# A change to a kernel

A Trainium2 kernel in Tile for eight cores. Each change is traced through the code before it is run; then its result is given, and at the end why.

## The inputs

From the reference program:

~~~python
D_MODEL = 2048
BATCH = 1
SEQ = 256
DEPTH = 2
CHUNK = 64
Q_BLOCK = 128
N_A = DEPTH // 2
N_B = DEPTH - N_A
RWKV_HEAD = 64
RWKV_HEADS = D_MODEL // RWKV_HEAD
DECAY_LORA = max(32, int(round(1.8 * D_MODEL ** 0.5 / 32)) * 32)
AAA_LORA = max(32, int(round(1.8 * D_MODEL ** 0.5 / 32)) * 32)
GN_EPS = 64e-5
DIFF_HEADS = D_MODEL // 256
DIFF_HEAD_DIM = D_MODEL // DIFF_HEADS // 2
SUBLN_EPS = 1e-5
DEEPNORM_ALPHA = (2.0 * DEPTH) ** 0.25
DEEPNORM_BETA = (8.0 * DEPTH) ** -0.25
LN_EPS = 1e-5
DEPTH_2 = 1
N_META = 16
POOL_WIDTH = D_MODEL // 2
POOL_WINDOWS = (2, 4, 8, 16)
N_POOL_GROUPS = len(POOL_WINDOWS)
POOL_GROUP_DIM = POOL_WIDTH // N_POOL_GROUPS
CONV_WIDTH = D_MODEL // 2
CONV_KERNEL = 31
D_FF = 4 * D_MODEL
IN_COLS = POOL_WIDTH + 2 * CONV_WIDTH + 2 * D_MODEL
RMS_EPS = 1e-6
_drawn_inputs = setup_float32
def setup_float32(seed=0):
    out = dict(first_inputs(seed))
    for name, value in second_inputs(seed + 1).items():
        if name != "x":
            out[name + "_2"] = value
    return out
def setup_float32(seed=0):
    import zlib
    import numpy as np
    out = dict(_drawn_inputs(seed))
    spreads = {}
    factors = {'a_mu_lora': 5.28,
     'a_w1': 8.0,
     'a_w2': 8.0,
     'a_k_k': 7.893,
     'a_k_a': 5.662,
     'a_gn_g': 5.921,
     'a_gn_b': 22.965,
     'b_lambda': 8.0,
     'b_subln_g': 7.82,
     'ln_b': 3.906,
     'b_dw_2': 3.358,
     'conv_ln_b_2': 6.52}
    for name, (base, spread) in spreads.items():
        noise = np.random.default_rng([zlib.crc32(name.encode()), seed]).standard_normal(out[name].shape)
        drawn = base * np.exp(spread * noise) if base else spread * noise
        out[name] = __import__('jax').numpy.asarray(drawn.astype(out[name].dtype))
    for name, factor in factors.items():
        out[name] = (out[name] * factor).astype(out[name].dtype)
    return out
def setup_inputs():
    return {k: jnp.asarray(v).astype(jnp.bfloat16) for k, v in setup_float32(0).items()}
~~~

## The kernel

This version passes the check below. Parts that the changes do not touch are left out, as marked.

~~~python
import math
import ml_dtypes
import numpy as np
import concourse.bass as bass
from concourse import mybir
A = mybir.ActivationFunctionType
O = mybir.AluOpType
X = mybir.AxisListType.X
BF = mybir.dt.bfloat16
F32 = mybir.dt.float32
R8 = ("core_a", "core_b", "hbm")
G8 = [list(range(8))]
ALPHA = 4.0 ** 0.25
LAM0 = 0.8 - 0.6 * math.exp(-0.3)
KC = 38.8
EM = math.exp(-0.5)
def input_shard_spec():
    last = (None, None, R8)
    return {
        "a_w_in": (None, None, None, R8),
        "a_w0": (None, R8), "a_w2": last, "a_a0": (None, R8), "a_a2": last,
        "a_k_k": (None, R8), "a_k_a": (None, R8), "a_r_k": (None, R8, None),
        "a_gn_g": (None, R8), "a_gn_b": (None, R8), "a_w_out": (None, R8, None),
        "w_k_shared": (None, R8), "w_v_shared": (None, R8),
        "b_w_out": (None, R8, None), "w_pool_out_2": last, "w_dw_2": last, "b_dw_2": (None, R8),
        "w_conv_out_2": last, "conv_ln_g_2": (None, R8), "conv_ln_b_2": (None, R8), "w_o_2": (None, R8, None), "w_up_2": last,
        "w_down_2": (None, R8, None),
    }
def _masks():
    t = np.arange(128)
    r, c = t[:, None], t[None, :]
    m = []
    m.append((r == c))
    m.append((r > c) & (r // 16 == c // 16))
    for b in (16, 32, 64):
        m.append((r // (2 * b) == c // (2 * b)) & (r // b > c // b))
    m.append((r < c) & (r // 16 == c // 16))
    m.append(r < c)
    m.append(r <= c)
    m.append(-1.0 * (r <= c))
    m.append((r // 64 == c // 64))
    m.append(np.full((128, 128), 1.0 / 2048))
    m.append(np.full((128, 128), 1.0 / 1024))
    m.append(np.full((128, 128), 1.0 / 256))
    hm = np.zeros((128, 128))
    for j in range(2):
        for q in range(2):
            hm[64 * q:64 * q + 64, j * 4 + 2 * j + q] = 1.0
    m.append(hm)
    return np.concatenate([np.asarray(a, np.float32) for a in m], 1)
def _percore():
# ... lines 52 to 65 left out
def kernel(tc, ins, outs):
    nc = tc.nc
    V, S, P, T, D = nc.vector, nc.scalar, nc.gpsimd, nc.tensor, nc.sync
# ... lines 69 to 72 left out
    HX = (0, 1)
    with tc.sbuf_pool(name="wp", bufs=1) as wp, tc.sbuf_pool(name="kp", bufs=1) as kp, \
# ... lines 75 to 78 left out
        def ps(shape, dt=F32):
            return pp.tile(shape, dt, name="ps", tag="ps")
        NB = dict(xs=2, Mo0=2, Mo1=2, Mo2=2, RB=2, KA=2, RK=2, gat=2, sb=2, f=2, sga=2, dc=2, oy=2, m_=2, zf=2, aT=2,
                  xg=2, e_=2, gs2=2, os=2)
        def tmp(shape, dt=BF, tag=None, bufs=None):
            return cur["tp"].tile(shape, dt, name=tag, tag=tag, bufs=bufs or NB.get(tag, 1))
        def mm(out, l, r, a=True, z=True):
            T.matmul(out, lhsT=l, rhs=r, start=a, stop=z)
        def tt(e, out, a, b, op):
            e.tensor_tensor(out=out, in0=a, in1=b, op=op)
        def ts(e, out, a, s1, op0, s2=None, op1=None):
            if op1 is None:
                e.tensor_scalar(out=out, in0=a, scalar1=s1, scalar2=None, op0=op0)
            else:
                e.tensor_scalar(out=out, in0=a, scalar1=s1, scalar2=s2, op0=op0, op1=op1)
        def act(out, in_, f, **k):
            S.activation(out=out, in_=in_, func=f, **k)
        def kpv(ap):
            return ap.rearrange("(k p) c -> p k c", p=128)
        def pkv(ap):
            return ap.rearrange("(p k) c -> p k c", p=128)
        def wload(t, src, n, dim=1):
            st = t.shape[1] // n
            for i in range(n):
                D.dma_start(out=t[:, i * st:(i + 1) * st, :], in_=src[:, i * st:(i + 1) * st, :])
        xt = wp.tile([128, 2, 2048], BF, name="xt", tag="xt")
        xr = ins["x"][0].rearrange("(a p) c -> p a c", p=128)
        D.dma_start(out=xt[:, 0, :], in_=xr[:, 0, :])
        D.dma_start(out=xt[:, 1, :], in_=xr[:, 1, :])
        mk = kp.tile([128, 14, 128], BF, name="mk")
        md = masks_d[:, :].rearrange("p (m c) -> p m c", c=128)
        P.dma_start(out=mk[:, 0, :], in_=md[:, 0, :])
        (I_, MD, MO16, MO32, MO64, MDT, MS, MI, MIN, BLK, O2048, O1024, O256, HM) = [mk[:, i, :] for i in range(14)]
        MOFF = [MO16, MO32, MO64]
        rows = kp.tile([128, 2, 128], BF, name="rows")
        V.memset(rows[:], 0.0)
        rowe = kp.tile([16, 128], BF, name="rowe")
        V.memset(rowe[:], 0.0)
        own = {}
        r0 = 0
        for k in ("a_w0", "a_a0", "a_k_k", "a_k_a", "a_r_k"):
            src = ins[k][0].flatten() if k == "a_r_k" else ins[k][0]
            P.dma_start(out=rowe[r0:r0 + 2, :], in_=src.rearrange("(r c) -> r c", c=128))
            own[k] = r0
            r0 += 2
        for k in ("conv_ln_g_2", "conv_ln_b_2"):
            P.dma_start(out=rowe[r0:r0 + 1, :], in_=ins[k][:, :])
            r0 += 1
        bdr = kp.tile([1, 128], BF, name="bdr")
        P.dma_start(out=bdr[:], in_=ins["b_dw_2"][:, :])
        mub = kp.tile([128, 6, 16], BF, name="mub")
        S.dma_start(out=mub[:, 0:4, :], in_=ins["a_mu_proj"][0].rearrange("s (p k) -> p s k", k=16))
        S.dma_start(out=mub[:, 4:6, :], in_=ins["a_mu_lora"][0].rearrange("s (p k) -> p s k", k=16))
        lora = wp.tile([128, 4, 16, 96], BF, name="lora", tag="lora")
        w1, a1, w1m = lora[:, 0], lora[:, 1], lora[:, 2:4]
        D.dma_start(out=w1, in_=pkv(ins["a_w1"][0]))
        D.dma_start(out=a1, in_=pkv(ins["a_a1"][0]))
        w2 = wp.tile([96, 256], BF, name="w2")
        a2 = wp.tile([96, 256], BF, name="a2")
        w32a = wp.tile([128, 4, 16, 256], BF, name="w32a", tag="w32a")
        wload(w32a[:, 1], pkv(ins["a_w_in"][0][1]), 2)
        D.dma_start(out=w2[:], in_=ins["a_w2"][0])
        D.dma_start(out=a2[:], in_=ins["a_a2"][0])
        wload(w32a[:, 0], pkv(ins["a_w_in"][0][0]), 2)
        P.dma_start(out=mk[:, 1:, :], in_=md[:, 1:, :])
        for i in (2, 3):
            wload(w32a[:, i], pkv(ins["a_w_in"][0][i]), 2)
        gnb = tmp([128, 2, 256], BF, "gnb")
        P.dma_start(out=gnb[:, 0, :], in_=ins["a_gn_g"][:, :].to_broadcast([128, 256]))
        P.dma_start(out=gnb[:, 1, :], in_=ins["a_gn_b"][:, :].to_broadcast([128, 256]))
        mt = tmp([16, 2048], BF, "Mo")
        P.dma_start(out=mt[:], in_=ins["meta_2"][:, :])
        wo1 = wp.tile([128, 2, 2048], BF, name="wo1", tag="wo")
        wload(wo1, kpv(ins["a_w_out"][0]), 2)
        core = kp.tile([128, 640], F32, name="core")
        D.dma_start(out=core[:], in_=core_d[bass.ds(pid_s, 1), :, :].rearrange("o p c -> p (o c)"))
        full = {}
        fr = [0, 0]
        for k, sl, src, n in (("ln_g0", 0, ins["ln_g"][0], 16), ("ln_b0", 0, ins["ln_b"][0], 16),
                              ("ln_g1", 0, ins["ln_g"][1], 16), ("ln_b1", 0, ins["ln_b"][1], 16),
                              ("g_pre", 0, ins["g_pre_mix_2"][0], 16), ("g_post", 0, ins["g_post_mix_2"][0], 16),
                              ("g_pml", 0, ins["g_pre_mlp_2"][0], 16), ("g_pom", 0, ins["g_post_mlp_2"][0], 16),
                              ("dw", 1, ins["w_dw_2"][0].flatten(), 31), ("subln", 1, ins["b_subln_g"][0], 2), ("pscale", 1, ins["pool_scale_2"][0], 8),
                              ("lam", 1, ins["b_lambda"][0].flatten(), 4)):
            D.dma_start(out=rows[fr[sl]:fr[sl] + n, sl, :], in_=src.rearrange("(r c) -> r c", c=128))
            full[k] = (sl, fr[sl], n)
            fr[sl] += n
        wo2 = wp.tile([128, 2, 2048], BF, name="wo2", tag="lora")
        wload(wo2, kpv(ins["b_w_out"][0]), 2)
        wgp = wp.tile([128, 2, 8, 256], BF, name="wgp", tag="xt")
        wgr, wpo = wgp[:, 0], wgp[:, 1]
        D.dma_start(out=wgr, in_=ins["w_pool_grp_2"][0].rearrange("g c d -> (g c) d").rearrange("(k p) d -> p k d", p=128))
        D.dma_start(out=wpo, in_=kpv(ins["w_pool_out_2"][0]))
        cst = kp.tile([128, 6], F32, name="cst")
# ... lines 173 to 175 left out
        ones32 = kp.tile([128, 128], F32, name="ones32")
        V.memset(ones32[:], 1.0)
        o2k32 = kp.tile([128, 128], F32, name="o2k32")
        V.memset(o2k32[:], 1.0 / 2048)
        muf = kp.tile([128, 6, 16], F32, name="muf")
        V.tensor_copy(muf[:], mub[:])
        xw = wp.tile([128, 16, 514], BF, name="xw", tag="w32b")
        xT, xx = xw[:, :, 0:258], xw[:, :, 258:514]
        V.memset(xT[:, :, 0:2], 0.0)
        xsb = wp.tile([128, 4, 16, 256], BF, name="xsb", tag="big")
        for h in HX:
            for b in range(2):
                pt = ps([128, 8, 128], BF)
                for i in range(8):
                    k = b * 8 + i
                    T.transpose(pt[:, i, :], xt[:, h, k::16], I_)
                o = xT[:, b * 8:b * 8 + 8, 2 + 128 * h:130 + 128 * h]
                if b:
                    act(o, pt[:], A.Copy)
                else:
                    V.tensor_copy(o, pt[:])
        vE = kp.tile([128, 16], F32, name="vE")
        pt = ps([128, 16], BF)
        T.transpose(pt[:], rowe[:], mk[0:16, 0, 0:16])
        V.tensor_copy(vE[:], pt[:])
        def own_c(k, j):
            return vE[:, own[k] + j:own[k] + j + 1]
        def sig(out, in_ap, shape, bias=None, tag="sgc"):
            c = tmp(shape, F32, tag)
            if bias is None:
                ts(V, c[:], in_ap, -40.0, O.max)
            else:
                for j in range(2):
                    ts(V, c[:, j], in_ap[j], bias[j], O.add, -40.0, O.max)
            act(c[:], c[:], A.Exp, scale=-1.0)
            act(c[:], c[:], A.Ln, bias=1.0)
            act(out, c[:], A.Exp, scale=-1.0)
        for i, w in enumerate((w1, a1)):
            tt(P, w1m[:, i], w, mub[:, 4 + i, :].unsqueeze(2).to_broadcast([128, 16, 96]), O.mult)
        x_ = xT[:, :, 2:258]
# ... lines 216 to 218 left out
        um0 = kp.tile([128, 16, 16], BF, name="um0")
        def meta_prep():
            mss = tmp([16, 2], F32, "mss")
            junk = tmp([16, 1024], BF, "AR")
            for i in range(2):
                act(junk[:], mt[:, i * 1024:(i + 1) * 1024], A.Square, accum_out=mss[:, i:i + 1])
            tt(V, mss[:, 0:1], mss[:, 0:1], mss[:, 1:2], O.add)
            act(mss[:, 0:1], mss[:, 0:1], A.Ln, scale=1.0 / 2048, bias=EPS6[0:16])
            act(mss[:, 0:1], mss[:, 0:1], A.Exp, scale=-0.5)
            ts(V, mt[:], mt[:], mss[:, 0:1], O.mult)
            pt = ps([128, 16, 16], BF)
            for k in range(16):
                T.transpose(pt[:, k, :], mt[:, k * 128:(k + 1) * 128], mk[0:16, 0, 0:16])
            act(um0[:], pt[:], A.Copy)
        xs = {}
        def mix(i):
            m_ = xsb[:, i]
            for k in range(16):
                if i < 2:
                    ts(V, m_[:, k, :], xx[:, k, :], muf[:, i, k:k + 1], O.mult)
                else:
                    act(m_[:, k, :], xx[:, k, :], A.Copy, scale=muf[:, i, k:k + 1])
            for b in range(2):
                sl = slice(8 * b, 8 * b + 8)
                tt(P if i == 3 and b else V, m_[:, sl, :], m_[:, sl, :], x_[:, sl, :], O.add)
            return m_
        xs[1] = mix(1)
        pl = [ps([96, 256]) for _ in range(2)]
        for i, w in enumerate((w1, a1)):
            for k in range(16):
                mm(pl[i][:], w[:, k, :], x_[:, k, :], k == 0, False)
            for k in range(16):
                mm(pl[i][:], w1m[:, i, k, :], xx[:, k, :], False, k == 15)
        th = tmp([96, 256], F32, "Z")
        ts(V, th[:], pl[0][:], -20.0, O.max)
        act(th[:], th[:], A.Exp, scale=-2.0)
        act(th[:], th[:], A.Ln, bias=1.0)
        act(th[:], th[:], A.Exp, scale=-1.0)
        thb = tmp([96, 2, 256], BF, "yo", 2)
        ts(V, thb[:, 0, :], th[:], 2.0, O.mult, -1.0, O.add)
        act(thb[:, 1, :], pl[1][:], A.Copy)
        pz = [[ps([128, 256]) for j in range(2)] for _ in range(2)]
        for i, w in enumerate((w2, a2)):
            for j in range(2):
                mm(pz[i][j][:], w[:, j * 128:(j + 1) * 128], thb[:, i, :])
        sg = tmp([128, 2, 256], F32, "sgd")
        sig(sg[:], [p[:] for p in pz[0]], [128, 2, 256], [own_c("a_w0", j) for j in range(2)])
        aa = tmp([128, 2, 256], F32, "aa")
        sig(aa[:], [p[:] for p in pz[1]], [128, 2, 256], [own_c("a_a0", j) for j in range(2)])
        cs = tmp([128, 2, 256], F32, "cs")
        for j in range(2):
            for h in HX:
                hs = slice(128 * h, 128 * h + 128)
                V.tensor_tensor_scan(out=cs[:, j, hs], data0=ones32[:], data1=sg[:, j, hs], initial=0.0, op0=O.mult, op1=O.add)
        tt(V, sg[:], cs[:], sg[:], O.subtract)
        pe = tmp([128, 2], F32, "pe")
        act(pe[:], cs[:, :, 127], A.Exp, scale=-EM)
        pex = tmp([128, 2, 256], F32, "pex")
        act(pex[:], sg[:], A.Exp, scale=-EM, bias=CKC)
        piv = tmp([128, 2, 256], F32, "piv")
        act(piv[:], cs[:], A.Exp, scale=EM, bias=CNKC)
        act(cs[:], cs[:], A.Exp, scale=-EM, bias=CKC)
        rkb = tmp([128, 2, 4], BF, "rkb")
        for j in range(2):
            ts(V, rkb[:, j, :], HM[:, 4 * j:4 * j + 4], own_c("a_r_k", j), O.mult)
        omka = tmp([128, 2], F32, "omka")
        ts(V, omka[:], vE[:, own["a_k_a"]:own["a_k_a"] + 2], -1.0, O.mult, 1.0, O.add)
        PL = tmp([128, 2, 128], F32, "PL")
        for j in range(2):
            ts(V, PL[:, j], BLK, pe[:, j:j + 1], O.mult)
        def projT(i, m_):
            pj = [ps([128, 256]) for j in range(2)]
            for j in range(2):
                for k in range(16):
                    mm(pj[j][:], w32a[:, i, k, j * 128:(j + 1) * 128], m_[:, k, :], k == 0, k == 15)
            return pj
        xs[0] = mix(0)
        meta_prep()
        pj = projT(1, xs[1])
        kk = tmp([128, 2, 256], F32, "kk")
        kr = tmp([128, 2, 256], BF, "kr")
        for j in range(2):
            ts(V, kk[:, j], pj[j][:], own_c("a_k_k", j), O.mult)
            act(kr[:, j], pj[j][:], A.Copy)
        ksq = tmp([128, 2, 256], BF, "ksq")
        act(ksq[:], kk[:], A.Square)
# ... lines 305 to 308 left out
        ts(V, rn[:], pn[:], 1e-24, O.max)
        act(rn[:], rn[:], A.Ln, scale=float(2 ** 24))
        act(rn[:], rn[:], A.Exp, scale=-0.5, bias=CLN)
        tt(V, kk[:], kk[:], rn[:], O.mult)
        k2 = tmp([128, 2, 256], F32, "k2")
# ... lines 314 to 316 left out
        AR = tmp([128, 2, 2, 256], BF, "AR")
        BT = tmp([128, 2, 256], BF, "BT")
        KT = tmp([128, 2, 256], BF, "KT")
# ... lines 320 to 323 left out
        xs[2] = mix(2)
        xs[3] = mix(3)
        pj = projT(0, xs[0])
# ... lines 327 to 330 left out
        Vt = tmp([128, 2, 4, 64], BF, "Vt")
        B1 = tmp([128, 2, 4, 64], F32, "B1")
        G1 = tmp([128, 2, 4, 64], F32, "G1")
        St = tmp([128, 2, 2, 64], BF, "St")
        yTs = kp.tile([128, 2, 2, 128], BF, name="yTs")
        def vproj():
            bon = tmp([128, 2, 4], F32, "bon")
            for h in HX:
                hs = slice(128 * h, 128 * h + 128)
                pb = ps([128, 4])
                for j in range(2):
                    mm(pb[:], rk[:, j, hs], rkb[:, j, :], j == 0, j == 1)
                V.tensor_copy(bon[:, h], pb[:])
                pj = ps([128, 256])
                for k in range(16):
                    mm(pj[:], xs[2][:, k, hs], w32a[:, 2, k, :], k == 0, k == 15)
                act(Vt[:, h].rearrange("p a b -> p (a b)"), pj[:], A.Copy)
                tt(P, B1[:, h], Vt[:, h], bon[:, h].unsqueeze(2).to_broadcast([128, 4, 64]), O.mult)
                b1f = B1[:, h].rearrange("p a b -> p (a b)")
                tt(P, b1f, b1f, gnb[:, 1, :], O.add)
        def gproj():
            for h in HX:
                hs = slice(128 * h, 128 * h + 128)
                pj = ps([128, 256])
                for k in range(16):
                    mm(pj[:], xs[3][:, k, hs], w32a[:, 3, k, :], k == 0, k == 15)
                gs = tmp([128, 256], F32, "ysq", 2)
                sig(gs[:], pj[:], [128, 256], tag="Z")
                tt(V, gs[:], gs[:], pj[:], O.mult)
                b1f = B1[:, h].rearrange("p a b -> p (a b)")
                tt(P, b1f, b1f, gs[:], O.mult)
                tt(P, G1[:, h].rearrange("p a b -> p (a b)"), gs[:], gnb[:, 0, :], O.mult)
        def b4(m, n=2):
            return m.unsqueeze(1).to_broadcast([128, n, 128])
        def step(h, lr, rr, tag, acc=None, eng="a"):
            p_ = ps([128, 4, 128])
            for n in range(4):
                if acc is not None:
                    mm(p_[:, n, :], I_, acc[:, n, :], True, False)
                mm(p_[:, n, :], lr[:, n, :], rr[:, n, :], acc is None, True)
            if tag is None:
                return p_
            o = pair[tag][:, h] if tag in pair else tmp([128, 4, 128], BF, tag)[:]
            if eng == "a":
                act(o, p_[:], A.Copy)
            else:
                V.tensor_copy(o, p_[:])
            return o
        pair = {}
        scr = [w32a[:, i].rearrange("p (t n) (m c) -> p t (n m) c", t=8, c=128) for i in HX]
        for k in ("Dm", "DT", "AB", "D2", "D2T", "D4", "D4T", "D8"):
            i = len(pair)
            pair[k] = scr[1][:, 2 * i:2 * i + 2] if i < 4 else scr[0][:, 2 * i - 8:2 * i - 6]
        for k, t in (("A1", "sgd"), ("A2", "sgc"), ("A4", "aa"), ("XT0", "cs"), ("X0", "pex"), ("XT1", "piv"), ("X1", "kk"),
                     ("XT2", "k2")):
            pair[k] = tmp([128, 2, 4, 128], BF, t)
        Mop = []
        def wkv(h):
            hs = slice(128 * h, 128 * h + 128)
            Dm, DT, AB = [pair[k][:, h] for k in ("Dm", "DT", "AB")]
            if not Mop:
                Mop.append(tmp([128, 2, 3, 4, 128], BF, "Mo"))
            Mo = [Mop[0][:, h, l] for l in range(3)]
            RB = tmp([128, 4, 128], BF, "RB")
            KA = tmp([128, 4, 128], BF, "KA")
            RK = tmp([128, 4, 128], BF, "RK")
            for q in range(2):
                r_ = slice(64 * q, 64 * q + 64)
                pab = ps([128, 2, 128])
                pba = ps([128, 2, 2, 128])
                for j in range(2):
                    mm(pab[:, j, :], AR[r_, j, 0, hs], BT[r_, j, hs])
                    mm(pba[:, j], BT[r_, j, hs], AR[r_, j, :, hs])
                tt(V, Dm[:, q::2, :], pab[:], b4(MD), O.mult)
                tt(V, DT[:, q::2, :], pba[:, :, 0, :], b4(MDT), O.mult)
                act(AB[:, q::2, :], pab[:], A.Copy)
                tt(V, RB[:, q::2, :], pba[:, :, 1, :], b4(MIN), O.mult)
            yield
            for l in range(3):
                tt(P, Mo[l], AB, b4(MOFF[l], 4), O.mult)
            A1 = pair["A1"][:, h]
            tt(V, A1, b4(I_, 4), DT, O.subtract)
            D2 = step(h, DT, Dm, "D2")
            D2T = step(h, Dm, DT, "D2T", eng="v")
            yield
            D4 = step(h, D2T, D2, "D4")
            A2 = step(h, D2, A1, "A2", A1, "v")
            D4T = step(h, D2, D2T, "D4T", eng="v")
            yield
            for q in range(2):
                r_ = slice(64 * q, 64 * q + 64)
                pka = ps([128, 2, 2, 128])
                for j in range(2):
                    mm(pka[:, j], KT[r_, j, hs], AR[r_, j, :, hs])
                tt(V, KA[:, q::2, :], pka[:, :, 0, :], b4(MS), O.mult)
                tt(V, RK[:, q::2, :], pka[:, :, 1, :], b4(MI), O.mult)
            D8 = step(h, D4T, D4, "D8")
            A4 = step(h, D4, A2, "A4", A2, "v")
            yield
            XT = step(h, D8, A4, "XT0", A4)
            yield
            px = ps([128, 4, 128], BF)
            for n in range(4):
                T.transpose(px[:, n, :], XT[:, n, :], I_)
            Xn = pair["X0"][:, h]
            V.tensor_copy(Xn, px[:])
            for l in range(3):
                Z = step(h, Mo[l], XT, "Z")
                yield
                p1 = step(h, Xn, Z, None)
                XT2 = pair["XT%d" % (l + 1)][:, h] if l < 2 else tmp([128, 4, 128], BF, "XT3", 2)[:]
                tt(V, XT2, XT, p1[:], O.subtract)
                if l < 2:
                    p2 = step(h, Z, Xn, None)
                    Xn2 = pair["X1"][:, h] if l == 0 else tmp([128, 4, 128], BF, "X2", 2)[:]
                    tt(V, Xn2, Xn, p2[:], O.subtract)
                    Xn = Xn2
                XT = XT2
                yield
            pw = ps([128, 4, 64])
            for n in range(4):
                mm(pw[:, n, :], KA[:, n, :], Vt[:, h, n, :], True, h == 0)
                if h:
                    mm(pw[:, n, :], AR[:, n // 2, 0, hs], St[:, n // 2, n % 2, :], False, True)
            W_ = tmp([128, 4, 64], BF, "W_")
            V.tensor_copy(W_[:], pw[:])
            pu = ps([128, 4, 64])
            for n in range(4):
                mm(pu[:, n, :], XT[:, n, :], W_[:, n, :])
            U_ = tmp([128, 4, 64], BF, "U_")
            act(U_[:], pu[:], A.Copy)
            if h == 0:
                kt_ = tmp([128, 2, 2, 128], BF, "kt_")
                pt = ps([128, 2, 2, 128], BF)
                for j in range(2):
                    T.transpose(pt[:, 0, j, :], KT[:, j, hs], I_)
                    T.transpose(pt[:, 1, j, :], BT[:, j, hs], I_)
                act(kt_[:, 0], pt[:, 0], A.Copy)
                act(kt_[:, 1], pt[:, 1], A.Copy, scale=-1.0)
                pS = ps([128, 2, 128])
                for j in range(2):
                    vv = Vt[:, h, 2 * j:2 * j + 2, :].rearrange("p a b -> p (a b)")
                    uu = U_[:, 2 * j:2 * j + 2, :].rearrange("p a b -> p (a b)")
                    mm(pS[:, j, :], kt_[:, 0, j, :], vv, True, False)
                    mm(pS[:, j, :], kt_[:, 1, j, :], uu, False, True)
                tt(V, St[:].rearrange("p a b c -> p a (b c)"), pS[:], PL[:], O.mult)
            yield
            py = ps([128, 4, 64])
            for n in range(4):
                mm(py[:, n, :], RK[:, n, :], Vt[:, h, n, :], True, False)
                mm(py[:, n, :], RB[:, n, :], U_[:, n, :], False, h == 0)
                if h:
                    mm(py[:, n, :], AR[:, n // 2, 1, hs], St[:, n // 2, n % 2, :], False, True)
            ysq = tmp([128, 4, 64], F32, "ysq", 2)
            act(ysq[:], py[:], A.Square)
            st = tmp([128, 2, 4], F32, "st", 2)
            V.tensor_reduce(out=st[:, 0, :], in_=py[:], axis=X, op=O.add)
            V.tensor_reduce(out=st[:, 1, :], in_=ysq[:], axis=X, op=O.add)
            ts(V, st[:], st[:], 1.0 / 64, O.mult)
            var = tmp([128, 4], F32, "var", 2)
            tt(V, var[:], st[:, 0, :], st[:, 0, :], O.mult)
            tt(V, var[:], st[:, 1, :], var[:], O.subtract)
            act(var[:], var[:], A.Ln, bias=GNE)
            act(var[:], var[:], A.Exp, scale=-0.5)
            tt(V, ysq[:], py[:], st[:, 0, :].unsqueeze(2).to_broadcast([128, 4, 64]), O.subtract)
            tt(V, ysq[:], ysq[:], var[:].unsqueeze(2).to_broadcast([128, 4, 64]), O.mult)
            tt(V, ysq[:], ysq[:], G1[:, h], O.mult)
            yo = tmp([128, 4, 64], BF, "yo", 2)
            tt(V, yo[:], ysq[:], B1[:, h], O.add)
            pt = ps([128, 2, 128], BF)
            for j in range(2):
                T.transpose(pt[:, j, :], yo[:, 2 * j:2 * j + 2, :].rearrange("p a b -> p (a b)"), I_)
            V.tensor_copy(yTs[:, h], pt[:])
            yield
        def drive(gens):
            gens = list(gens)
            while gens:
                for g in list(gens):
                    if next(g, "end") == "end":
                        gens.remove(g)
        vproj()
        gproj()
        w32b = wp.tile([128, 4, 16, 256], BF, name="w32b", tag="w32b")
        qg = kpv(ins["b_w_qg"][0])
        wload(w32b[:, 1], kpv(ins["w_k_shared"][:, :]), 2)
# ... lines 516 to 518 left out
        big = wp.tile([128, 16384], BF, name="big", tag="big")
# ... lines 520 to 524 left out
        for i in range(2):
            D.dma_start(out=wi2[:, :, 384 + i * 256:640 + i * 256], in_=wi[:, :, bass.ds(pid_s * 256 + 3072 + 2048 * i, 256)])
        D.dma_start(out=wco, in_=kpv(ins["w_conv_out_2"][0]))
        wk = [wkv(0), wkv(1)]
        drive(wk)
        vT = kp.tile([128, 2, 128], F32, name="vT")
        for s_ in range(2):
            pt = ps([128, 128], BF)
            T.transpose(pt[:], rows[:, s_, :], I_)
            act(vT[:, s_, :], pt[:], A.Copy)
        def vec(k):
            s_, c, n = full[k]
            return vT[:, s_, c:c + n]
        c1.__exit__(None, None, None)
        c2 = tc.sbuf_pool(name="wq", bufs=1, reuse_waits="tile")
        wq = c2.__enter__()
# ... lines 541 to 545 left out
        w_up = wp.tile([128, 16, 1024], BF, name="w_up", tag="w32a")
        wload(w_up, kpv(ins["w_up_2"][0]), 8)
        xo = kp.tile([128, 2, 16, 16], BF, name="xo")
        pt = ps([128, 2, 16, 16], BF)
# ... lines 550 to 552 left out
        act(xo[:], pt[:], A.Copy)
        def coll(dst, src, h, **kw):
            with tc.collective(replica_groups=G8, shared_outs=[dst[:]], sems=1, stream="h%d" % h) as cc:
                inc = cc.remote_dma_broadcast_einops(dst[:], src[:], remote_sem=cc.sems[0], **kw)
                cc.wait_inc(cc.sems[0], inc, acquire=[dst[:]])
        def ag_tok(src, h, tag="xg"):
            g_ = tmp([128, 8, 16, 16], BF, tag)
            coll(g_, src, h, repeat="R p k t -> S p R k t")
            return g_
        def bt(stat, n):
            return stat.unsqueeze(1).to_broadcast([128, n, stat.shape[1]])
        def g16(k):
            return vec(k).unsqueeze(2).to_broadcast([128, 16, 16])
        def rt(ap):
            return ap.rearrange("p (r t) -> p r t", t=16)
# ... lines 568 to 608 left out
        def resid_ln(pf, base, gk, bk, h, out):
            zf = tmp([128, 16, 16], F32, "zf")
            V.scalar_tensor_tensor(out=zf[:], in0=base, scalar=ALPHA, in1=pf[:], op0=O.mult, op1=O.add)
            mu, rs = stats(zf[:], h, EPS5, True)
            tt(V, zf[:], zf[:], bt(mu, 16), O.subtract)
            tt(V, zf[:], zf[:], bt(rs, 16), O.mult)
            tt(V, zf[:], zf[:], g16(gk), O.mult)
            tt(V, out, zf[:], g16(bk), O.add)
        def colproj(w, g, c0, nt=16):
            p_ = ps([128, 2, 128])
            for j in range(2):
                for k in range(nt):
                    mm(rt(p_[:, j, :]) if nt == 16 else p_[:, j, :], w[:, k, c0 + j * 128:c0 + (j + 1) * 128], g(k), k == 0, k == nt - 1)
            return p_
# ... lines 623 to 628 left out
        le = kp.tile([128, 2], F32, name="le")
        act(le[:], pq[:], A.Exp)
        nlam = kp.tile([128, 1], F32, name="nlam")
        tt(P, nlam[:], le[:, 1:2], le[:, 0:1], O.subtract)
        ts(P, nlam[:], nlam[:], -LAM0, O.add)
        sln = kp.tile([128, 2], F32, name="sln")
        ts(P, sln[:], vec("subln"), 1.0 - LAM0, O.mult)
        kT = kp.tile([128, 2, 256], BF, name="kT")
        vS = kp.tile([128, 2, 256], BF, name="vS")
        x1s = kp.tile([128, 2, 16, 16], F32, name="x1s", tag="x1s")
        x2s = kp.tile([128, 2, 16, 16], F32, name="x2s")
# ... lines 640 to 711 left out
        drive([seg1(0), seg1(1)])
        def gate(ap, src):
            P.tensor_copy(out=ap, in_=src)
        wo3 = wp.tile([128, 2, 2048], BF, name="wo3", tag="wo")
# ... lines 716 to 719 left out
        w_dn = wp.tile([128, 8, 2048], BF, name="w_dn", tag="w32b")
        wdv = kpv(ins["w_down_2"][0])
        def load_dn(lo, hi, src):
            for i in range(lo, hi):
                gate(w_dn[0:1, i, 0:1], src[0:1, 0, 0, 0:1])
                D.dma_start(out=w_dn[:, i, :], in_=wdv[:, i, :])
        band = kp.tile([128, 2, 128], BF, name="band")
        P.tensor_copy(band[:].rearrange("p a b -> p (a b)"), core[:, 384:640])
        diag = wq.tile([128, 31, 128], BF, name="diag")
        wgc = wp.tile([128, 2, 8, 256], BF, name="wgc", tag="lora")
# ... lines 730 to 747 left out
        um = kp.tile([128, 16, 16], BF, name="um")
        tt(V, um[:], um0[:], g16("g_pre"), O.mult)
        apad = kp.tile([128, 286], BF, name="apad")
        P.memset(apad[:, 0:14], 0.0)
        zmt = kp.tile([16, 128], BF, name="zmt")
# ... lines 753 to 756 left out
        bmt = kp.tile([16, 128], BF, name="bmt")
        P.dma_start(out=bmt[:], in_=band[112:128, 1, :])
        def glu(u_, n, dst):
            pv = ps([128, 2, 128])
            for i in range(2):
                for k in range(16):
                    o = pv[:, i, 0:n]
                    mm(rt(o) if n == 128 else o, wi2[:, k, 128 + 128 * i:256 + 128 * i], u_(k), k == 0, k == 15)
            c = tmp([128, 128], F32, "csc")
            ts(V, c[:, 0:n], pv[:, 1, 0:n], -40.0, O.max)
            act(c[:, 0:n], c[:, 0:n], A.Exp, scale=-1.0)
            act(c[:, 0:n], c[:, 0:n], A.Ln, bias=1.0)
            act(c[:, 0:n], c[:, 0:n], A.Exp, scale=-1.0)
            tt(V, dst, c[:, 0:n], pv[:, 0, 0:n], O.mult)
        glu(lambda k: um[:, k, :], 16, apad[:, 14:30])
        zS = kp.tile([128, 2, 128], BF, name="zS")
        oneb = kp.tile([1, 128], BF, name="oneb")
        P.memset(oneb[:], 1.0)
        def seg2(h):
# ... lines 776 to 888 left out
            og = wp.tile([16, 8, 2048], BF, name="og%d" % h, tag=("w32a", "w32b")[h])
# ... lines 890 to 892 left out
        hs_ = kp.tile([128, 2, 16, 16], F32, name="hs_", tag="x1s")
# ... lines 894 to 897 left out
~~~

## The check

Each version is built for the chip and then run in the instruction-level simulator with its race detector on. The run must end, and the outputs must be finite and agree with the reference within bounds. A version can fail by a data race, a semaphore race, a deadlock, NaN or inf, wrong values, a read of memory that it has not written, or a refusal by the build. The simulator fills memory that was never written with NaN and refuses most reads of bytes that still belong to an earlier tile. Tile gives a tile its slot at its first write; tiles of one tag take their slots in the order in which the code first writes them, while other ready work may be reordered; a deadlock over slots is found when the kernel is built. The race detector takes semaphore waits and drains, with what follows from them, as order. Queue order serves between TensorE's matmuls and transposes, except in the row-tile case below; on another engine it does not order a compute instruction's write after an earlier compute instruction's read, whatever the distance. It also counts as data races, when nothing orders them, two engines on one PSUM bank and 32-partition quadrant, reads included; two matmuls from different row tiles of one tiling mode into one bank and quadrant; and two Pool instructions in which different Q7 cores both read or both write the same 16 partitions, the cores being counted from each operand's start partition. A wait on an engine's compute instruction covers its earlier compute instructions. Most reads of SBUF or PSUM bytes last written under another tensor's name are refused, padding included.

## Change 1, to the kernel above

~~~diff
--- before.py
+++ after.py
@@ -33,7 +33,7 @@
     m.append((r == c))
     m.append((r > c) & (r // 16 == c // 16))
     for b in (16, 32, 64):
-        m.append((r // (2 * b) == c // (2 * b)) & (r // b > c // b))
+        m.append(-1.0 * ((r // (2 * b) == c // (2 * b)) & (r // b > c // b)))
     m.append((r < c) & (r // 16 == c // 16))
     m.append(r < c)
     m.append(r <= c)
@@ -110,29 +110,27 @@
         P.dma_start(out=mk[:, 0, :], in_=md[:, 0, :])
         (I_, MD, MO16, MO32, MO64, MDT, MS, MI, MIN, BLK, O2048, O1024, O256, HM) = [mk[:, i, :] for i in range(14)]
         MOFF = [MO16, MO32, MO64]
+        mub = kp.tile([128, 6, 16], BF, name="mub")
+        P.dma_start(out=mub[:, 4:6, :], in_=ins["a_mu_lora"][0].rearrange("s (p k) -> p s k", k=16))
+        P.dma_start(out=mub[:, 0:4, :], in_=ins["a_mu_proj"][0].rearrange("s (p k) -> p s k", k=16))
         rows = kp.tile([128, 2, 128], BF, name="rows")
         V.memset(rows[:], 0.0)
         rowe = kp.tile([16, 128], BF, name="rowe")
         V.memset(rowe[:], 0.0)
         own = {}
         r0 = 0
-        for k in ("a_w0", "a_a0", "a_k_k", "a_k_a", "a_r_k"):
+        for k in ("a_w0", "a_a0", "a_k_k", "a_k_a", "a_r_k", "conv_ln_g_2", "conv_ln_b_2"):
+            n = 1 if k.startswith("conv") else 2
             src = ins[k][0].flatten() if k == "a_r_k" else ins[k][0]
-            P.dma_start(out=rowe[r0:r0 + 2, :], in_=src.rearrange("(r c) -> r c", c=128))
+            (D if r0 < 4 else S).dma_start(out=rowe[r0:r0 + n, :], in_=src.rearrange("(r c) -> r c", c=128))
             own[k] = r0
-            r0 += 2
-        for k in ("conv_ln_g_2", "conv_ln_b_2"):
-            P.dma_start(out=rowe[r0:r0 + 1, :], in_=ins[k][:, :])
-            r0 += 1
-        bdr = kp.tile([1, 128], BF, name="bdr")
-        P.dma_start(out=bdr[:], in_=ins["b_dw_2"][:, :])
-        mub = kp.tile([128, 6, 16], BF, name="mub")
-        S.dma_start(out=mub[:, 0:4, :], in_=ins["a_mu_proj"][0].rearrange("s (p k) -> p s k", k=16))
-        S.dma_start(out=mub[:, 4:6, :], in_=ins["a_mu_lora"][0].rearrange("s (p k) -> p s k", k=16))
+            r0 += n
         lora = wp.tile([128, 4, 16, 96], BF, name="lora", tag="lora")
         w1, a1, w1m = lora[:, 0], lora[:, 1], lora[:, 2:4]
         D.dma_start(out=w1, in_=pkv(ins["a_w1"][0]))
         D.dma_start(out=a1, in_=pkv(ins["a_a1"][0]))
+        mt = tmp([16, 2048], BF, "Mo")
+        D.dma_start(out=mt[:], in_=ins["meta_2"][:, :])
         w2 = wp.tile([96, 256], BF, name="w2")
         a2 = wp.tile([96, 256], BF, name="a2")
         w32a = wp.tile([128, 4, 16, 256], BF, name="w32a", tag="w32a")
@@ -140,14 +138,14 @@
         D.dma_start(out=w2[:], in_=ins["a_w2"][0])
         D.dma_start(out=a2[:], in_=ins["a_a2"][0])
         wload(w32a[:, 0], pkv(ins["a_w_in"][0][0]), 2)
-        P.dma_start(out=mk[:, 1:, :], in_=md[:, 1:, :])
+        D.dma_start(out=mk[:, 1:, :], in_=md[:, 1:, :])
         for i in (2, 3):
             wload(w32a[:, i], pkv(ins["a_w_in"][0][i]), 2)
         gnb = tmp([128, 2, 256], BF, "gnb")
-        P.dma_start(out=gnb[:, 0, :], in_=ins["a_gn_g"][:, :].to_broadcast([128, 256]))
-        P.dma_start(out=gnb[:, 1, :], in_=ins["a_gn_b"][:, :].to_broadcast([128, 256]))
-        mt = tmp([16, 2048], BF, "Mo")
-        P.dma_start(out=mt[:], in_=ins["meta_2"][:, :])
+        D.dma_start(out=gnb[:, 0, :], in_=ins["a_gn_g"][:, :].to_broadcast([128, 256]))
+        D.dma_start(out=gnb[:, 1, :], in_=ins["a_gn_b"][:, :].to_broadcast([128, 256]))
+        bdr = kp.tile([1, 128], BF, name="bdr")
+        D.dma_start(out=bdr[:], in_=ins["b_dw_2"][:, :])
         wo1 = wp.tile([128, 2, 2048], BF, name="wo1", tag="wo")
         wload(wo1, kpv(ins["a_w_out"][0]), 2)
         core = kp.tile([128, 640], F32, name="core")
@@ -194,10 +192,6 @@
                     act(o, pt[:], A.Copy)
                 else:
                     V.tensor_copy(o, pt[:])
-        vE = kp.tile([128, 16], F32, name="vE")
-        pt = ps([128, 16], BF)
-        T.transpose(pt[:], rowe[:], mk[0:16, 0, 0:16])
-        V.tensor_copy(vE[:], pt[:])
         def own_c(k, j):
             return vE[:, own[k] + j:own[k] + j + 1]
         def sig(out, in_ap, shape, bias=None, tag="sgc"):
@@ -240,16 +234,16 @@
                     act(m_[:, k, :], xx[:, k, :], A.Copy, scale=muf[:, i, k:k + 1])
             for b in range(2):
                 sl = slice(8 * b, 8 * b + 8)
-                tt(P if i == 3 and b else V, m_[:, sl, :], m_[:, sl, :], x_[:, sl, :], O.add)
+                tt(P if i == 2 or i == 3 and b else V, m_[:, sl, :], m_[:, sl, :], x_[:, sl, :], O.add)
             return m_
-        xs[1] = mix(1)
         pl = [ps([96, 256]) for _ in range(2)]
         for i, w in enumerate((w1, a1)):
             for k in range(16):
                 mm(pl[i][:], w[:, k, :], x_[:, k, :], k == 0, False)
             for k in range(16):
                 mm(pl[i][:], w1m[:, i, k, :], xx[:, k, :], False, k == 15)
-        th = tmp([96, 256], F32, "Z")
+        xs[1] = mix(1)
+        th = tmp([96, 256], F32, "ysq", 2)
         ts(V, th[:], pl[0][:], -20.0, O.max)
         act(th[:], th[:], A.Exp, scale=-2.0)
         act(th[:], th[:], A.Ln, bias=1.0)
@@ -261,6 +255,10 @@
         for i, w in enumerate((w2, a2)):
             for j in range(2):
                 mm(pz[i][j][:], w[:, j * 128:(j + 1) * 128], thb[:, i, :])
+        vE = kp.tile([128, 16], F32, name="vE")
+        pt = ps([128, 16], BF)
+        T.transpose(pt[:], rowe[:], mk[0:16, 0, 0:16])
+        V.tensor_copy(vE[:], pt[:])
         sg = tmp([128, 2, 256], F32, "sgd")
         sig(sg[:], [p[:] for p in pz[0]], [128, 2, 256], [own_c("a_w0", j) for j in range(2)])
         aa = tmp([128, 2, 256], F32, "aa")
@@ -293,8 +291,8 @@
                     mm(pj[j][:], w32a[:, i, k, j * 128:(j + 1) * 128], m_[:, k, :], k == 0, k == 15)
             return pj
         xs[0] = mix(0)
+        pj = projT(1, xs[1])
         meta_prep()
-        pj = projT(1, xs[1])
         kk = tmp([128, 2, 256], F32, "kk")
         kr = tmp([128, 2, 256], BF, "kr")
         for j in range(2):
@@ -355,118 +353,107 @@
                 for k in range(16):
                     mm(pj[:], xs[3][:, k, hs], w32a[:, 3, k, :], k == 0, k == 15)
                 gs = tmp([128, 256], F32, "ysq", 2)
-                sig(gs[:], pj[:], [128, 256], tag="Z")
+                sig(gs[:], pj[:], [128, 256], tag="sgg")
                 tt(V, gs[:], gs[:], pj[:], O.mult)
                 b1f = B1[:, h].rearrange("p a b -> p (a b)")
                 tt(P, b1f, b1f, gs[:], O.mult)
                 tt(P, G1[:, h].rearrange("p a b -> p (a b)"), gs[:], gnb[:, 0, :], O.mult)
         def b4(m, n=2):
             return m.unsqueeze(1).to_broadcast([128, n, 128])
-        def step(h, lr, rr, tag, acc=None, eng="a"):
-            p_ = ps([128, 4, 128])
-            for n in range(4):
-                if acc is not None:
-                    mm(p_[:, n, :], I_, acc[:, n, :], True, False)
-                mm(p_[:, n, :], lr[:, n, :], rr[:, n, :], acc is None, True)
-            if tag is None:
-                return p_
-            o = pair[tag][:, h] if tag in pair else tmp([128, 4, 128], BF, tag)[:]
-            if eng == "a":
-                act(o, p_[:], A.Copy)
-            else:
-                V.tensor_copy(o, p_[:])
-            return o
         pair = {}
         scr = [w32a[:, i].rearrange("p (t n) (m c) -> p t (n m) c", t=8, c=128) for i in HX]
         for k in ("Dm", "DT", "AB", "D2", "D2T", "D4", "D4T", "D8"):
             i = len(pair)
             pair[k] = scr[1][:, 2 * i:2 * i + 2] if i < 4 else scr[0][:, 2 * i - 8:2 * i - 6]
         for k, t in (("A1", "sgd"), ("A2", "sgc"), ("A4", "aa"), ("XT0", "cs"), ("X0", "pex"), ("XT1", "piv"), ("X1", "kk"),
-                     ("XT2", "k2")):
+                     ("XT2", "k2"), ("RB", "RB"), ("KA", "KA"), ("RK", "RK"), ("XT3", "XT3"), ("X2", "X2")):
             pair[k] = tmp([128, 2, 4, 128], BF, t)
-        Mop = []
-        def wkv(h):
+        Mo = tmp([128, 2, 3, 4, 128], BF, "Mo")
+        def wkv(h, q):
             hs = slice(128 * h, 128 * h + 128)
-            Dm, DT, AB = [pair[k][:, h] for k in ("Dm", "DT", "AB")]
-            if not Mop:
-                Mop.append(tmp([128, 2, 3, 4, 128], BF, "Mo"))
-            Mo = [Mop[0][:, h, l] for l in range(3)]
-            RB = tmp([128, 4, 128], BF, "RB")
-            KA = tmp([128, 4, 128], BF, "KA")
-            RK = tmp([128, 4, 128], BF, "RK")
-            for q in range(2):
-                r_ = slice(64 * q, 64 * q + 64)
-                pab = ps([128, 2, 128])
-                pba = ps([128, 2, 2, 128])
+            r_ = slice(64 * q, 64 * q + 64)
+            u = {k: t[:, h, 2 * q:2 * q + 2, :] for k, t in pair.items()}
+            def step(lr, rr, tag, acc=None, eng="a"):
+                p_ = ps([128, 2, 128])
                 for j in range(2):
-                    mm(pab[:, j, :], AR[r_, j, 0, hs], BT[r_, j, hs])
-                    mm(pba[:, j], BT[r_, j, hs], AR[r_, j, :, hs])
-                tt(V, Dm[:, q::2, :], pab[:], b4(MD), O.mult)
-                tt(V, DT[:, q::2, :], pba[:, :, 0, :], b4(MDT), O.mult)
-                act(AB[:, q::2, :], pab[:], A.Copy)
-                tt(V, RB[:, q::2, :], pba[:, :, 1, :], b4(MIN), O.mult)
-            yield
+                    if acc is not None:
+                        mm(p_[:, j, :], I_, acc[:, j, :], True, False)
+                    mm(p_[:, j, :], lr[:, j, :], rr[:, j, :], acc is None, True)
+                o = u[tag] if tag in u else tmp([128, 2, 128], BF, tag, 4)[:]
+                if eng == "a":
+                    act(o, p_[:], A.Copy)
+                else:
+                    V.tensor_copy(o, p_[:])
+                return o
+            pab = ps([128, 2, 128])
+            pba = ps([128, 2, 2, 128])
+            for j in range(2):
+                mm(pab[:, j, :], AR[r_, j, 0, hs], BT[r_, j, hs])
+                mm(pba[:, j], BT[r_, j, hs], AR[r_, j, :, hs])
+            tt(V, u["Dm"], pab[:], b4(MD), O.mult)
+            tt(V, u["DT"], pba[:, :, 0, :], b4(MDT), O.mult)
+            act(u["AB"], pab[:], A.Copy)
+            tt(V, u["A1"], b4(I_), u["DT"], O.subtract)
+            tt(V, u["RB"], pba[:, :, 1, :], b4(MIN), O.mult)
             for l in range(3):
-                tt(P, Mo[l], AB, b4(MOFF[l], 4), O.mult)
-            A1 = pair["A1"][:, h]
-            tt(V, A1, b4(I_, 4), DT, O.subtract)
-            D2 = step(h, DT, Dm, "D2")
-            D2T = step(h, Dm, DT, "D2T", eng="v")
-            yield
-            D4 = step(h, D2T, D2, "D4")
-            A2 = step(h, D2, A1, "A2", A1, "v")
-            D4T = step(h, D2, D2T, "D4T", eng="v")
-            yield
-            for q in range(2):
-                r_ = slice(64 * q, 64 * q + 64)
-                pka = ps([128, 2, 2, 128])
-                for j in range(2):
-                    mm(pka[:, j], KT[r_, j, hs], AR[r_, j, :, hs])
-                tt(V, KA[:, q::2, :], pka[:, :, 0, :], b4(MS), O.mult)
-                tt(V, RK[:, q::2, :], pka[:, :, 1, :], b4(MI), O.mult)
-            D8 = step(h, D4T, D4, "D8")
-            A4 = step(h, D4, A2, "A4", A2, "v")
-            yield
-            XT = step(h, D8, A4, "XT0", A4)
-            yield
-            px = ps([128, 4, 128], BF)
-            for n in range(4):
-                T.transpose(px[:, n, :], XT[:, n, :], I_)
-            Xn = pair["X0"][:, h]
+                tt(P, Mo[:, h, l, 2 * q:2 * q + 2, :], u["AB"], b4(MOFF[l]), O.mult)
+            yield
+            D2 = step(u["DT"], u["Dm"], "D2")
+            D2T = step(u["Dm"], u["DT"], "D2T", eng="v")
+            yield
+            D4 = step(D2T, D2, "D4")
+            D4T = step(D2, D2T, "D4T", eng="v")
+            A2 = step(D2, u["A1"], "A2", u["A1"])
+            yield
+            D8 = step(D4T, D4, "D8")
+            A4 = step(D4, A2, "A4", A2, "v")
+            yield
+            XT = step(D8, A4, "XT0", A4)
+            pka = ps([128, 2, 2, 128])
+            for j in range(2):
+                mm(pka[:, j], KT[r_, j, hs], AR[r_, j, :, hs])
+            tt(V, u["KA"], pka[:, :, 0, :], b4(MS), O.mult)
+            tt(V, u["RK"], pka[:, :, 1, :], b4(MI), O.mult)
+            yield
+            px = ps([128, 2, 128], BF)
+            for j in range(2):
+                T.transpose(px[:, j, :], XT[:, j, :], I_)
+            Xn = u["X0"]
             V.tensor_copy(Xn, px[:])
             for l in range(3):
-                Z = step(h, Mo[l], XT, "Z")
+                Z = step(Mo[:, h, l, 2 * q:2 * q + 2, :], XT, "Z")
                 yield
-                p1 = step(h, Xn, Z, None)
-                XT2 = pair["XT%d" % (l + 1)][:, h] if l < 2 else tmp([128, 4, 128], BF, "XT3", 2)[:]
-                tt(V, XT2, XT, p1[:], O.subtract)
+                XT2 = step(Xn, Z, "XT%d" % (l + 1), XT)
                 if l < 2:
-                    p2 = step(h, Z, Xn, None)
-                    Xn2 = pair["X1"][:, h] if l == 0 else tmp([128, 4, 128], BF, "X2", 2)[:]
-                    tt(V, Xn2, Xn, p2[:], O.subtract)
-                    Xn = Xn2
+                    Xn = step(Z, Xn, "X%d" % (l + 1), Xn, "v")
                 XT = XT2
                 yield
+        kt_ = tmp([128, 2, 2, 128], BF, "kt_")
+        def ktok():
+            pt = ps([128, 2, 2, 128], BF)
+            for j in range(2):
+                T.transpose(pt[:, 0, j, :], KT[:, j, 0:128], I_)
+                T.transpose(pt[:, 1, j, :], BT[:, j, 0:128], I_)
+            act(kt_[:, 0], pt[:, 0], A.Copy)
+            act(kt_[:, 1], pt[:, 1], A.Copy, scale=-1.0)
+        def wtail(h):
+            hs = slice(128 * h, 128 * h + 128)
+            ix = lambda n: 2 * (n % 2) + n // 2
+            KA, RK, RB, XT = [pair[k][:, h] for k in ("KA", "RK", "RB", "XT3")]
+            r64 = lambda n: slice(64 * (n % 2), 64 * (n % 2) + 64)
             pw = ps([128, 4, 64])
             for n in range(4):
-                mm(pw[:, n, :], KA[:, n, :], Vt[:, h, n, :], True, h == 0)
+                mm(pw[:, n, :], KA[:, ix(n), :], Vt[:, h, n, :], True, h == 0)
                 if h:
                     mm(pw[:, n, :], AR[:, n // 2, 0, hs], St[:, n // 2, n % 2, :], False, True)
             W_ = tmp([128, 4, 64], BF, "W_")
             V.tensor_copy(W_[:], pw[:])
             pu = ps([128, 4, 64])
             for n in range(4):
-                mm(pu[:, n, :], XT[:, n, :], W_[:, n, :])
-            U_ = tmp([128, 4, 64], BF, "U_")
+                mm(pu[:, n, :], XT[:, ix(n), :], W_[:, n, :])
+            U_ = tmp([128, 4, 64], BF, "U_", 2)
             act(U_[:], pu[:], A.Copy)
             if h == 0:
-                kt_ = tmp([128, 2, 2, 128], BF, "kt_")
-                pt = ps([128, 2, 2, 128], BF)
-                for j in range(2):
-                    T.transpose(pt[:, 0, j, :], KT[:, j, hs], I_)
-                    T.transpose(pt[:, 1, j, :], BT[:, j, hs], I_)
-                act(kt_[:, 0], pt[:, 0], A.Copy)
-                act(kt_[:, 1], pt[:, 1], A.Copy, scale=-1.0)
                 pS = ps([128, 2, 128])
                 for j in range(2):
                     vv = Vt[:, h, 2 * j:2 * j + 2, :].rearrange("p a b -> p (a b)")
@@ -474,13 +461,13 @@
                     mm(pS[:, j, :], kt_[:, 0, j, :], vv, True, False)
                     mm(pS[:, j, :], kt_[:, 1, j, :], uu, False, True)
                 tt(V, St[:].rearrange("p a b c -> p a (b c)"), pS[:], PL[:], O.mult)
-            yield
             py = ps([128, 4, 64])
             for n in range(4):
-                mm(py[:, n, :], RK[:, n, :], Vt[:, h, n, :], True, False)
-                mm(py[:, n, :], RB[:, n, :], U_[:, n, :], False, h == 0)
+                mm(py[:, n, :], RK[:, ix(n), :], Vt[:, h, n, :], True, False)
+                mm(py[:, n, :], RB[:, ix(n), :], U_[:, n, :], False, h == 0)
                 if h:
                     mm(py[:, n, :], AR[:, n // 2, 1, hs], St[:, n // 2, n % 2, :], False, True)
+            yield
             ysq = tmp([128, 4, 64], F32, "ysq", 2)
             act(ysq[:], py[:], A.Square)
             st = tmp([128, 2, 4], F32, "st", 2)
@@ -493,10 +480,11 @@
             act(var[:], var[:], A.Ln, bias=GNE)
             act(var[:], var[:], A.Exp, scale=-0.5)
             tt(V, ysq[:], py[:], st[:, 0, :].unsqueeze(2).to_broadcast([128, 4, 64]), O.subtract)
+            tt(V, ysq[:], ysq[:], G1[:, h], O.mult)
             tt(V, ysq[:], ysq[:], var[:].unsqueeze(2).to_broadcast([128, 4, 64]), O.mult)
-            tt(V, ysq[:], ysq[:], G1[:, h], O.mult)
             yo = tmp([128, 4, 64], BF, "yo", 2)
             tt(V, yo[:], ysq[:], B1[:, h], O.add)
+            yield
             pt = ps([128, 2, 128], BF)
             for j in range(2):
                 T.transpose(pt[:, j, :], yo[:, 2 * j:2 * j + 2, :].rearrange("p a b -> p (a b)"), I_)
@@ -508,7 +496,12 @@
                 for g in list(gens):
                     if next(g, "end") == "end":
                         gens.remove(g)
+        wk = [wkv(h, q) for h in HX for q in range(2)]
+        for _ in range(2):
+            for g in wk:
+                next(g)
         vproj()
+        ktok()
         gproj()
         w32b = wp.tile([128, 4, 16, 256], BF, name="w32b", tag="w32b")
         qg = kpv(ins["b_w_qg"][0])
@@ -525,8 +518,8 @@
         for i in range(2):
             D.dma_start(out=wi2[:, :, 384 + i * 256:640 + i * 256], in_=wi[:, :, bass.ds(pid_s * 256 + 3072 + 2048 * i, 256)])
         D.dma_start(out=wco, in_=kpv(ins["w_conv_out_2"][0]))
-        wk = [wkv(0), wkv(1)]
         drive(wk)
+        drive([wtail(0), wtail(1)])
         vT = kp.tile([128, 2, 128], F32, name="vT")
         for s_ in range(2):
             pt = ps([128, 128], BF)
~~~

### Trace

1. The diff in order:
 - `_masks`: the three MO masks (mk 2 to 4) change sign.
 - `mub` moves to the Pool queue. The `rowe` rows go to SP or ACT. `bdr`, `mt`, `mk[:, 1:]` and `gnb` go to SP.
 - `vE` is built later, `mix(1)` follows the `pl` matmuls, and `mix(2)` adds on Pool.
 - `th` takes tag `ysq`, and `meta_prep` follows `projT(1)`.
 - `gproj` uses new tag `sgg`.
 - `wkv(h)` becomes `wkv(h, q)` with two-head PSUM tiles. `RB`, `KA`, `RK`, `XT3` and `X2` become pair tiles, `Z` gets 4 slots and `U_` 2.
 - `ktok` and `wtail` are split off. Two rounds of `wkv` run before `vproj`.

2. Do the signs still agree? The old code had `XT2 = XT - Xn.T@Z` and `Xn2 = Xn - Z.T@Xn`, with Z linear in Mo. Now Mo is negated, so Z is negated, and `step(Xn, Z, ..., XT)` adds `I_.T@XT + Xn.T@Z`. Both updates keep their value. `MOFF` is used only for Mo in the printed lines.

3. Head order. Old slot n = 2j+q; new slot is 2q+j. `ix(n) = 2*(n%2)+n//2` gives n=0→0, 1→2, 2→1, 3→3. Head 1 is j=0, q=1, stored at 2; head 2 is j=1, q=0, stored at 1. `wtail` applies `ix` to KA, RK, RB and XT, while Vt, W_, U_ and St stay in n order, so the pairing agrees. `r64` is unused.

4. Names. For l=0,1,2 the tags are XT1, XT2, XT3, and X1, X2 for l<2. All are in `pair`, so `u[tag]` exists. Only "Z" falls through to `tmp(..., 4)`. `scr[i]` is [128,8,4,128], so each scratch pair is [128,2,4,128] and `u[k]` is [128,2,128], matching `b4(m)`.

5. Matmul row tiles. `AR[r_, ...]` with r_ 0:64 or 64:128 gives row tiles 0 and 64. Each generator has one q and its own `pab`, `pba` and `pka`, so two row tiles never share a live bank. In `step`, j=0 ends (start, then accumulate) before j=1 starts in the same bank. The Trainium skill says a start flag clears the written bits of the bank, not data; j=0 has no later accumulation, so nothing is lost.

6. Do the early rounds overwrite weights in use? Dm, DT, AB and D2 lie in `w32a[:, 1]`, and D2T onwards in `w32a[:, 0]`. `projT(1)` and `projT(0)` both precede in code, and the overlap on one tile is tracked. `vproj` and `gproj` read slices 2 and 3. No live bytes are lost.

7. Slots by tag. Z: the four generators write Z for l=0, use them in the next round, then write l=1; four slots serve. `Mo`: mt, then Mo, with mt's last read in `meta_prep`, before the first `wkv`. `AR`: junk, then AR. `sgc`: in the printed lines two sig tiles, then A2 in round 3. `gproj` no longer uses Z. `ysq`: th, gs, gs, ysq, ysq over two slots. `W_` is read by the `pu` matmuls before `wtail(1)` writes its own. St is written in `wtail(0)`'s first part and read in `wtail(1)`'s. No cycle.

8. PSUM: `vE`'s pt is now written while four `pz` tiles wait for it, so five slots are needed. The pool's `bufs` is among the left-out lines; nothing printed shows fewer than five.

9. DMA legality. The moves to SP carry no cast for bf16 inputs. `md` is bf16 only if the left-out lines make it so; `ml_dtypes` is imported, which fits. `rowe` rows stay 0, 2, 4, 6, 8, 10, 11, so `conv_ln` keeps 10 and 11. `vE` is set before the first printed `own_c`.

10. Space: does the growth fit? By tag, in bytes per partition:
 - wp: xt 8192, lora 12288, w2 and a2 1024, w32a 32768, wo 8192, w32b 32768, big 32768; total 128000.
 - kp, printed tiles: mk 3584, rows 512, rowe 256, bdr 256, mub 192, core 2560, cst 24, ones32 and o2k32 1024, muf 384, vE 64, um0 512, yTs 1024, vT 1024, xo 1024, le, nlam and sln 20, kT and vS 2048, x1s and x2s 4096, band and um 1024, apad 572, zmt and bmt 512, zS 512, oneb 256; total 21480.

11. The first temporary pool, live with both. Unchanged tags: gnb 1024, Mo 6144, AR 2048, ysq 2048, yo 2048, six of sgd, sgc, aa, cs, pex and piv 12288, PL 1024, kk 2048, kr 1024, ksq 1024, k2 2048, BT and KT 2048, Vt 1024, B1 and G1 4096, St 512, W_ 512, kt_ 1024; 41984. Changed tags: `NB` still gives `RB=2`, `KA=2`, `RK=2`, and their tiles have grown from 1024 to 2048, so 3 × 2 × 2048 = 12288 (was 6144). XT3 and X2 are 4096 as before, Z 4 × 512 = 2048 (was 1024), sgg 1024 (new), U_ 1024 (was 512); 20480. Small ones (mss, pe, rkb, omka, bon, st, var) come to about 170 before padding. Total about 62630; growth 8704.

12. Sum: 128000 + 21480 + 62630 = 212110. The Trainium skill gives about 208 KiB usable on trn2, that is 224 less 16 of descriptor scratch. A few hundred bytes remain before `rn` (it multiplies `kk`, an F32 [128,2,256], so 2048 if it has a tag of its own), `rk` (1024 if bf16 with its own tag) and any kp tile in left-out lines. Before the change about 9.6 KiB remained for those. `rn` and `rk` are tiles whose tags are not printed; `rn` alone, on its own tag, puts the total at about 214160, past the limit by over 1 KiB.

13. Weighing. Signs, head order, row tiles, tag order and early scratch writes close in printed lines. The open place is space: single pair tiles under tags that still reserve two slots take 6144 extra bytes, and printed tiles alone come within 1 KiB of the limit. An unprinted tag of 1 KiB suffices to overflow, though `rn` and `rk` may share old tags. The forecast is a refusal for space at build, with a pass the close alternative.

Verdict before the run: the build refuses it (chance of passing: 45 in 100).

### Result

The version passed the check.

## Why change 1 passed

A near version was refused by the build:

~~~text
AssertionError: In a pool, same tags must have the same bufs, align_bytes and offset, but bufs 4 != 1 or align_bytes 32 != 32 or offset None != None for Z
~~~

From that version to this one:

~~~diff
--- before.py
+++ after.py
@@ -244,5 +244,5 @@
                 mm(pl[i][:], w1m[:, i, k, :], xx[:, k, :], False, k == 15)
         xs[1] = mix(1)
-        th = tmp([96, 256], F32, "Z")
+        th = tmp([96, 256], F32, "ysq", 2)
         ts(V, th[:], pl[0][:], -20.0, O.max)
         act(th[:], th[:], A.Exp, scale=-2.0)
@@ -354,5 +354,5 @@
                     mm(pj[:], xs[3][:, k, hs], w32a[:, 3, k, :], k == 0, k == 15)
                 gs = tmp([128, 256], F32, "ysq", 2)
-                sig(gs[:], pj[:], [128, 256], tag="Z")
+                sig(gs[:], pj[:], [128, 256], tag="sgg")
                 tt(V, gs[:], gs[:], pj[:], O.mult)
                 b1f = B1[:, h].rearrange("p a b -> p (a b)")
~~~

The place most easily broken is tag `Z`. The new `step` asks for it with four slots: `tmp([128, 2, 128], BF, tag, 4)`. In the near version, `th = tmp([96, 256], F32, "Z")` and `sig(..., tag="Z")` still asked for the same tag without a count. `Z` is not in `NB`, so `NB.get(tag, 1)` gave them 1.

The builder's message states the rule: tiles of one tag in a pool must have the same bufs, "bufs 4 != 1 ... for Z". The alignment (32 and 32) and the offset (None and None) agree, so only the slot count is at fault.

This version moves `th` to `"ysq", 2`, the count used by `gs` in `gproj` and by `ysq` in the tail. It gives `gproj` the new tag `sgg`, whose only printed request takes one slot. Among the printed lines, `Z` is then requested only by `step`. The earlier kernel could share `Z` because its `step` also took the default of one.

The arithmetic holds too. The negated masks negate Z, so `step(Xn, Z, ..., XT)` adds what used to be subtracted. `ix` maps heads 0, 1, 2, 3 to 0, 2, 1, 3, which matches the `2 * q:2 * q + 2` layout.

On a chip. No chip run of this version is shown, and a pass in the simulator leaves that open.

The trace in hindsight. Step 12 went wrong. Its 212110 bytes for the listed tiles was under its limit of about 208 KiB, and it became a refusal only by supposing that `rn` had its own tag. A full total could not be formed from the printed lines, so it could support no refusal. The printed growth, 6144 + 1024 + 1024 + 512 = 8704 bytes, is right. The room before the change is about 9 KiB, not 9.6.

Step 7 counted four slots for `Z` and saw that `gproj` had left the tag, but never compared bufs between requests of one tag. `tmp(shape, F32, tag)` in `sig`, `NB.get(tag, 1)` and the explicit 4 in `step` showed why `th` and the `sig` call in `gproj` could not stay on `Z` with one slot.

To carry over. When a change gives a tag a new slot count, list every request of that tag in the pool, defaults and helper calls included, and check that the counts agree. A space total that depends on unprinted tags does not support a refusal.
